# A change to a kernel

A Trainium2 kernel in Tile. Each change is traced through the code before it is run; then its result is given, and at the end why.

## The inputs

From the reference program:

~~~python
D_MODEL = 1024
BATCH = 1
SEQ = 256
DEPTH = 2
D_CONV_A = 512
CONV_A_WIDTH = 3
D_CONV_B = 512
CONV_B_WIDTH = 31
N_HEADS = 16
HEAD_DIM = 64
D_ATTN = N_HEADS * HEAD_DIM
BLOCK_Q = 128
N_GROUPS = 4
EXPERTS_PER_GROUP = 8
N_EXPERTS = N_GROUPS * EXPERTS_PER_GROUP
TOP_K = 2
D_EXPERT = 512
ROW_CHUNK = 256
LN_EPS = 1e-5
DEEPNORM_ALPHA = (2 * DEPTH) ** 0.25
DEEPNORM_BETA = (8 * DEPTH) ** -0.25
N_EVEN = (DEPTH + 1) // 2
N_ODD = DEPTH // 2
D_IN_EVEN = 3 * D_CONV_A + 2 * D_CONV_B
D_MIX_EVEN = D_CONV_A + D_CONV_B
N_HEADS_2 = D_MODEL // HEAD_DIM
MOBA_HEADS = N_HEADS_2 // 2
DIL_HEADS = N_HEADS_2 - MOBA_HEADS
MOBA_BLOCK = 256
MOBA_TOPK = 3
MOBA_QCHUNK = 16
DIL_PAIRS = ((128, 1), (512, 4), (2048, 16))
DIL_BLOCK = 128
NSA_HEADS = N_HEADS_2
NSA_GROUPS = 4
NSA_HPG = NSA_HEADS // NSA_GROUPS
NSA_CMP_LEN = 32
NSA_CMP_STRIDE = 16
NSA_CMP_HIDDEN = 2 * HEAD_DIM
NSA_SEL_BLOCK = 64
NSA_SEL_TOPN = 16
NSA_WINDOW = 512
NSA_WIN_BLOCK = 128
NSA_QCHUNK = 32
def setup_inputs(seed=0):
    out = dict(first_inputs(seed))
    for name, value in second_inputs(seed + 1).items():
        if name != "x":
            out[name + "_2"] = value
    return out
def setup_inputs(seed=0):
    import zlib
    import numpy as np
    out = dict(_drawn_inputs(seed))
    spreads = {}
    factors = {'even_conv_b_bias': 4.733,
     'even_norm_b_b': 8.0,
     'router_group_b': 8.0,
     'router_expert_b': 7.54,
     'norm_mix_2': 8.0,
     'norm_ffn_2': 5.122,
     'norm_ple_2': 200.0,
     'qn_moba_2': 8.0,
     'kn_moba_2': 8.0,
     'qn_dil_2': 8.0,
     'kn_dil_2': 8.0,
     'qn_nsa_2': 8.0,
     'kn_cmp_2': 88.179,
     'kn_slc_2': 8.0,
     'kn_win_2': 8.0,
     'cmp_k_pos_2': 8.0,
     'cmp_k_b1_2': 64.0,
     'cmp_k_b2_2': 170.788,
     'cmp_v_pos_2': 23.47,
     'cmp_v_b1_2': 200.0,
     'cmp_v_b2_2': 64.0}
    for name, (base, spread) in spreads.items():
        noise = np.random.default_rng([zlib.crc32(name.encode()), seed]).standard_normal(out[name].shape)
        drawn = base * np.exp(spread * noise) if base else spread * noise
        out[name] = jnp.asarray(drawn.astype(out[name].dtype))
    for name, factor in factors.items():
        out[name] = (out[name] * factor).astype(out[name].dtype)
    return out
~~~

## The kernel

This version passes the check below. Parts that the changes do not touch are left out, as marked.

~~~python
import heapq
from collections import deque
from contextlib import ExitStack
import numpy as np
import concourse.bass as bass
import concourse.tile as tile
from concourse import mybir
from concourse._compat import with_exitstack
F32 = mybir.dt.float32
F32R = mybir.dt.float32r
BF = mybir.dt.bfloat16
I32 = mybir.dt.int32
AF = mybir.ActivationFunctionType
OP = mybir.AluOpType
AX = mybir.AxisListType
PSUM = bass.MemoryType.PSUM
DRAM = bass.MemoryType.DRAM
SEQ = 256
D = 1024
# ... lines 20 to 23 left out
CAP = 32
NE = 32
NF = 11
LN_MIX_G, LN_MIX_B, LN_FFN_G, LN_FFN_B, NORM = 0, 2, 4, 6, 8
# ... lines 28 to 49 left out
def tile_kernel(ctx: ExitStack, tc: tile.TileContext, A, out, first=0, last=9):
    nc = tc.nc
    V, S, G, T, Q = nc.vector, nc.scalar, nc.gpsimd, nc.tensor, nc.sync
    NA, NB, NC, ND = 7, 6, 4, 3
    const = ctx.enter_context(tc.tile_pool(name="const", bufs=1))
    sm = ctx.enter_context(tc.tile_pool(name="sm", bufs=2))
    wa = ctx.enter_context(tc.tile_pool(name="wa", bufs=NA))
    hl = ctx.enter_context(tc.tile_pool(name="hl", bufs=4))
# ... lines 58 to 60 left out
    def bank():
        return psum.tile([128, 512], F32, name="ps", tag="ps")
    items, halves = [], []
    def dense(view, kind):
# ... lines 65 to 72 left out
        elif kind == "feat":
# ... lines 74 to 76 left out
        elif kind == "gate":
# ... lines 78 to 90 left out
    stage_half = {}
    moe_items = {}
    for s in range(first, last + 1):
        stage_half[s] = len(halves)
# ... lines 95 to 102 left out
        elif s in (1, 3):
            moe_items[s] = len(items)
            for e in range(NE):
# ... lines 106 to 109 left out
        elif s == 2:
# ... lines 111 to 115 left out
        elif s == 4:
# ... lines 117 to 120 left out
        elif s in (5, 8):
# ... lines 122 to 127 left out
        elif s in (6, 9):
# ... lines 129 to 131 left out
        else:
            w = A["w_in_nsa_2"][0]
            for j, n in enumerate(("k", "v")):
# ... lines 135 to 143 left out
    block2 = min([i for i, h, c in halves[stage_half[4]:]], default=0) if 4 in stage_half else \
# ... lines 145 to 151 left out
    def usable(p, i):
# ... lines 153 to 156 left out
        return p == "b" or any(s in with_c and m <= i < m + 6 * NE for s, m in moe_items.items())
# ... lines 158 to 183 left out
    for i, sh, cut in halves:
        half_uses[i] = half_uses.get(i, 0) + 1
    here = [0]
    on_pool = [False]
    begun = set()
    def split_high(n):
        while high_at[0] < min(n, len(halves)):
            j = high_at[0]
            i, (k, m), cut = halves[j]
            src = cut(take(i))
            h = hl.tile([128, 1024], F32R, name="wh", tag="h")
            l = hl.tile([128, 1024], F32R, name="wl", tag="l")
            hv, lv = [t[:, :k * m].rearrange("p (k n) -> p k n", k=k) for t in (h, l)]
            S.activation(hv, src, AF.Copy)
            split_tiles[j] = (hv, lv, src)
            high_at[0] += 1
    def split_to(n):
        split_high(n)
        while split_at[0] < min(n, len(halves)):
            j = split_at[0]
            i = halves[j][0]
            hv, lv, src = split_tiles[j]
            eng = G if on_pool[0] else V
            eng.tensor_tensor(out=lv, in0=src, in1=hv.bitcast(F32), op=OP.subtract)
            split_tiles[j] = (hv, lv)
            half_uses[i] -= 1
            if not half_uses[i]:
                done(i)
            split_at[0] += 1
    def limit(n):
        for s in (1, 3):
            if s in moe_items and s not in begun:
                n = min(n, stage_half[s])
        return n
    def half(look=0):
        j = here[0]
        split_to(limit(j + 1 + look))
# ... lines 221 to 230 left out
    def tick():
# ... lines 232 to 234 left out
        split_to(limit(here[0] + 3))
# ... lines 236 to 239 left out
    x = const.tile([128, 2, D], F32, name="x")
# ... lines 241 to 256 left out
    ident = const.tile([128, 128], F32, name="ident")
    G.affine_select(ident, ones_t, [[-1, 128]], OP.is_equal, 0.0, base=0, channel_multiplier=1)
# ... lines 259 to 261 left out
    def vector_loads(vr):
        lo, hi = (0 if first < 4 else 8), (14 if last > 3 else 8)
        for j, n in enumerate(("ln_mix_g", "ln_mix_b", "ln_ffn_g", "ln_ffn_b", "norm_mix_2", "norm_ffn_2",
# ... lines 265 to 269 left out
        def go():
            ps = bank()
            for k in range(8):
                T.transpose(ps[:, k * 14:k * 14 + hi], vr[0:hi, k * 128:(k + 1) * 128], ident[:hi, :hi])
# ... lines 274 to 287 left out
    if last > 3:
# ... lines 289 to 291 left out
    def block2_consts(ta, tb):
# ... lines 293 to 296 left out
        for j, n in enumerate(("qn_moba_2", "qn_dil_2", "qn_nsa_2", "kn_moba_2", "kn_dil_2", "kn_cmp_2",
# ... lines 298 to 303 left out
        def go():
            ps = bank()
            T.transpose(ps[:, 0:8], qrows.rearrange("p a b -> p (a b)"), ident[:8, :8])
# ... lines 307 to 322 left out
    def warm(n):
        ps = bank()
        for _ in range(n if first < 4 else 0):
            T.matmul(ps, onesb, onesb[:, None, :].to_broadcast([128, 4, 128]), start=True, stop=True)
    def mm3(ps, lh, ll, rh, rl, start, stop, **kw):
        T.matmul(ps, lh, rh, start=start, stop=False, **kw)
        T.matmul(ps, lh, rl, start=False, stop=False, **kw)
        T.matmul(ps, ll, rh, start=False, stop=stop, **kw)
    def feat_unit(xh, xl, opening=False):
        ps = bank()
# ... lines 333 to 346 left out
        ps = bank()[:, 0:256]
# ... lines 348 to 351 left out
    def tok_unit(xh, xl):
        ps = bank()
        for kh in range(2):
            h, l = half()
            for c in range(2):
                s = slice(c * 128, (c + 1) * 128)
                for kk in range(4):
                    k = kh * 4 + kk
                    mm3(ps[:, c * 256:(c + 1) * 256], xh[:, k, s], xl[:, k, s], h[:, kk, :], l[:, kk, :],
                        k == 0 and c == 0, k == 7, skip_group_check=True)
# ... lines 362 to 365 left out
    def rstd(src, eps, scale, name):
        n = src.shape[1]
        t = sm.tile([128, n], F32, name=name + "e")
        V.tensor_scalar(t, src, scale, eps, op0=OP.mult, op1=OP.add)
        r = sm.tile([128, n], F32, name=name + "r")
# ... lines 371 to 382 left out
    class Rows:
        def __init__(self, c):
            self.c = c
            self.st = sm.tile([128, 2, 6], F32, name="lnst")
            self.src = [x[:, c, n * 512:(n + 1) * 512] for n in range(2)]
        def add(self, n, ps):
            v = self.src[n]
            V.scalar_tensor_tensor(v, v, ALPHA, ps, op0=OP.mult, op1=OP.add)
            V.bn_stats(self.st[:, n, :], v)
        def take(self, n, ps):
            self.src[n] = ps
            V.bn_stats(self.st[:, n, :], ps)
        def begin(self):
# ... lines 396 to 411 stand in the diff
        for i in range(4):
            k = 4 * kq + i
            T.transpose(ps[:, i * 128:(i + 1) * 128], v[:, k * 128:(k + 1) * 128], ident)
        return ps.rearrange("p (k t) -> p k t", k=4)
    def mixer_out(yh, yl, layer):
        acc = [[bank() for _ in range(2)] for _ in range(2)]
        for u in range(4):
            h, l = half()
            for c in range(2):
                s = slice(c * 128, (c + 1) * 128)
                for k in range(4):
                    mm3(acc[c][u // 2][:, (u % 2) * 256:(u % 2) * 256 + 256], yh[:, k, s], yl[:, k, s], h[:, k, :],
                        l[:, k, :], k == 0 and u % 2 == 0, False, skip_group_check=True)
            tick()
        drain()
        split_to(limit(here[0] + 4))
        hs = [half() for _ in range(4)]
        rows_ = [Rows(c) for c in range(2)]
        for c in range(2):
            s = slice(c * 128, (c + 1) * 128)
            for q, n in ((0, 0), (0, 1), (1, 0), (1, 1)) if not c else ((0, 0), (1, 0), (0, 1), (1, 1)):
                h, l = hs[2 * q + n]
                for i in range(2):
                    k = 4 + 2 * q + i
                    mm3(acc[c][n], yh[:, k, s], yl[:, k, s], h[:, i, :], l[:, i, :], False, k == 7,
                        skip_group_check=True)
                if q:
                    rows_[c].add(n, acc[c][n])
            rows_[c].begin()
            rows_[c].end(x[:, c, :])
        give_c(2 * layer + 1)
    def conv_mix():
        with tc.tile_pool(name="cm", bufs=1, reuse_waits="tile") as cp:
# ... lines 445 to 470 left out
            V.tensor_reduce(out=i4, in_=ident.rearrange("p (s f) -> p f s", s=4), axis=AX.X, op=OP.add)
            wv = cp.tile([128, 4, 4, 8], F32, name="wv")
            G.memset(wv, 0.0)
            for c in range(2):
                for kq in range(2):
                    v = turned(c, kq)
                    s = (slice(None), slice(4 * kq, 4 * kq + 4), slice(c * 128, (c + 1) * 128))
                    S.activation(xh[s], v, AF.Copy)
                    V.tensor_tensor(out=xl[s], in0=v, in1=xh[s].bitcast(F32), op=OP.subtract)
                split_to(c + 1)
            def vecs():
                ps = bank()
                for b in range(4):
                    T.transpose(ps[:, b * 37:(b + 1) * 37], fvr[:, b * 128:(b + 1) * 128], ident[:37, :37])
                V.tensor_copy(vec.rearrange("p a b -> p (a b)"), ps[:, :148])
            def tap_rows():
                for s in range(4):
                    n = 8 - s // 3
                    for c in range(4):
                        o, v = wv[32 * s:32 * s + 32, :, c, 0:n], vec[32 * c:32 * c + 32, :, 3 + s:4 + s + 4 * (n - 1):4]
                        if c % 2:
                            S.activation(o, v, AF.Copy)
                        else:
                            V.tensor_copy(o, v)
            def tap_diag(i):
                V.tensor_tensor(out=wd[i], in0=i4[:, None, :].to_broadcast([128, 64, 32]),
                                in1=wv[:, 2 * i:2 * i + 2].rearrange("p b c q -> p (b c q)")[:, :, None]
                                .to_broadcast([128, 64, 32]), op=OP.mult)
            def shifted():
                for b in range(2):
                    ps = [bank()[:, 0:28 + SEQ] for _ in range(4)]
                    for s in range(4):
                        for c in range(4):
                            f = slice(32 * c, 32 * c + 32)
                            T.matmul(ps[c][32 * s:32 * s + 32], ident[f, f], gp[f, b, s:s + 28 + SEQ], start=True,
                                     stop=True)
                    for c in range(4):
                        if c % 2:
                            S.activation(gs[:, b, c, :], ps[c], AF.Copy)
                        else:
                            V.tensor_copy(gs[:, b, c, :], ps[c])
            def conv(i):
# ... lines 513 to 518 left out
                for b in range(2):
                    S.activation(yb[:, 2 * i + b, :], ps[:, b * SEQ:(b + 1) * SEQ], AF.Identity,
                                 bias=vec[:, 2 * i + b, 34:35])
# ... lines 522 to 540 left out
            def b_sum():
# ... lines 542 to 544 left out
                for b in range(4):
                    V.tensor_tensor(out=yb[:, b, :], in0=yb[:, b, :], in1=m[:, :256], op=OP.subtract)
                    S.activation(sq[:, b, :], yb[:, b, :], AF.Square)
            def b_stats():
                p2 = bank()
                for b in range(4):
                    for c in range(2):
                        T.matmul(p2[:, c:c + 1], sq[:, b, c * 128:(c + 1) * 128], o512[:, 0:1],
                                 start=b == 0 and c == 0, stop=b == 3, skip_group_check=True)
                kept["r"] = rstd(p2[:, 0:2], LN_EPS, 1.0, "bn")
            def b_scale():
                sd = bank()
                rc = cp.tile([128, 2, 128], F32, name="rc", tag="sg")
                V.tensor_copy(rc, kept["r"][:, :, None].to_broadcast([128, 2, 128]))
                for c in range(2):
                    T.transpose(sd[:, c * 128:(c + 1) * 128], rc[:, c, :], ident)
                for b in range(4):
                    V.tensor_tensor(out=yb[:, b, :], in0=yb[:, b, :], in1=sd[:, 0:256], op=OP.mult)
                    S.activation(yb[:, b, :], yb[:, b, :], AF.Silu, scale=vec[:, b, 35:36], bias=vec[:, b, 36:37])
            def b_split(yh, yl):
                for b in range(0, 4, 2):
                    S.activation(yh[:, 4 + b:6 + b, :], yb[:, b:b + 2, :], AF.Copy)
                    V.tensor_tensor(out=yl[:, 4 + b:6 + b, :], in0=yb[:, b:b + 2, :],
                                    in1=yh[:, 4 + b:6 + b, :].bitcast(F32), op=OP.subtract)
            for i in range(2):
                pc = feat_unit(xh, xl)
                sc = cp.tile([128, 2, SEQ], F32, name="sc", tag="sg")
                S.activation(sc, pc.rearrange("p (a b) -> p a b", a=2), AF.Copy)
# ... lines 573 to 575 left out
                for b in range(2):
                    S.activation(ya[:, b, :], ap[:, b, 0:SEQ], AF.Copy, scale=vec[:, 2 * i + b, 0:1])
# ... lines 578 to 581 left out
                if not i:
                    conv(1)
                    yh, yl = take_c(2)
                    for n, f in enumerate((b_sum, b_stats, b_scale, lambda: b_split(yh, yl))):
                        later(n + 1, f)
                pb = feat_unit(xh, xl)
                s = slice(2 * i, 2 * i + 2)
                V.tensor_tensor(out=ya, in0=ya, in1=pb.rearrange("p (a b) -> p a b", a=2), op=OP.mult)
                S.activation(yh[:, s, :], ya, AF.Copy)
                V.tensor_tensor(out=yl[:, s, :], in0=ya, in1=yh[:, s, :].bitcast(F32), op=OP.subtract)
            give_c(1)
            mixer_out(yh, yl, 0)
    rt = {}
    def router_loads(layer):
        mp = rt["pool"]
# ... lines 597 to 602 left out
        def go():
# ... lines 604 to 609 left out
            V.tensor_tensor(out=rw, in0=rw, in1=fvec[:, :, g:g + 1].to_broadcast([128, 8, 36]), op=OP.mult)
            rt.update(rw=rw, lgc=lgc)
        return go
    def router(mp):
        rw = rt["rw"]
        xt = [hl.tile([128, 4, SEQ], F32, name="xt", tag="l") for _ in range(2)]
# ... lines 616 to 618 left out
        def logits(c):
            s = slice(c * 128, (c + 1) * 128)
            for kq in range(2):
                S.activation(xt[kq][:, :, s], turned(c, kq), AF.Copy)
            warm(2)
            T.matmul(lg[c], ones_t[0:1, :], rt["lgc"], start=True, stop=False)
# ... lines 625 to 632 left out
        dt = hl.tile([128, D], F32, name="dt", tag="l")
        dsp = dt[:, 0:512].rearrange("p (c e s) -> p c e s", c=2, e=8)
# ... lines 635 to 637 left out
        def choose(c, between=None):
            b = slice(c, c + 1)
# ... lines 640 to 642 left out
            V.tensor_tensor_reduce(out=em[:, c].rearrange("p (g e) -> p g e", g=4),
                                   in0=lg[c][:, 4:36].rearrange("p (g e) -> p g e", g=4),
                                   in1=pen[:, c, :, None].to_broadcast([128, 4, 8]), scale=1.0, scalar=-3e38,
                                   op0=OP.add, op1=OP.max, accum_out=m1[:, b])
            if between:
                between()
            largest(eq1[:, c], mx1[:, b], em[:, c], m1[:, b], 32)
            V.tensor_scalar(eq2[:, c], eq1[:, c], mx1[:, b], -3.0 * BIG, op0=OP.is_equal, op1=OP.mult)
            V.tensor_tensor_reduce(out=em[:, c], in0=em[:, c], in1=eq2[:, c], scale=1.0, scalar=-3e38, op0=OP.add,
# ... lines 652 to 655 left out
        def place(c):
            q = slice(c * 32, (c + 1) * 32)
# ... lines 658 to 661 left out
            V.tensor_tensor(out=dsp[:, c, 0:4], in0=pos[:, c, 0:4, None].to_broadcast([128, 4, CAP]),
                            in1=iot[:, None, :].to_broadcast([128, 4, CAP]), op=OP.is_equal)
        def first():
            place(0)
            warm(8)
            gather_mm(pg, 0, dsp[:, 0, 0:4])
# ... lines 668 to 675 left out
        gather_mm(pg, 1, dsp[:, 1, 0:4])
        rt.update(pos=pos, first=pg, dt=dt)
        def weights():
# ... lines 679 to 685 left out
            for c in range(2):
                V.tensor_scalar(ge[:, c], lg[c][:, 0:4], gm[:, c:c + 1], None, op0=OP.subtract)
            S.activation(ge, ge, AF.Exp)
            V.tensor_reduce(out=gg, in_=ge, axis=AX.X, op=OP.add)
            V.tensor_tensor(out=m2, in0=m2, in1=m1, op=OP.subtract)
# ... lines 691 to 694 left out
            V.tensor_tensor(out=oh1, in0=oh1, in1=den[:, :, None].to_broadcast([128, 2, 32]), op=OP.mult)
            V.tensor_tensor(out=oh2, in0=oh2, in1=m2[:, :, None].to_broadcast([128, 2, 32]), op=OP.mult)
            V.tensor_tensor(out=oh1, in0=oh1, in1=oh2, op=OP.add)
            rt.update(wt=oh1, flag=flag)
        rt["weights"] = weights
    def gather_mm(ps, c, dsp):
        for k in range(8):
            T.matmul(ps[k // 4][:, k % 4 * 128:k % 4 * 128 + 128], x[:, c, k * 128:(k + 1) * 128],
                     dsp.rearrange("p e s -> p (e s)"), start=k % 4 == 0 and c == 0, stop=c == 1,
                     skip_group_check=True)
    def moe(layer):
        stage = 2 * layer + 1
        with tc.tile_pool(name="wd", bufs=ND, reuse_waits="tile") as wd, \
                tc.tile_pool(name="mg", bufs=2, reuse_waits="tile") as mg:
            pools["d"] = wd
            begun.add(stage)
# ... lines 711 to 713 left out
            base = moe_items[stage]
            acc = [bank() for _ in range(4)]
            gain, bias = fv(LN_MIX_G + layer), fv(LN_MIX_B + layer)
            xgs, y4s, hts = {}, {}, {}
            dsp = rt["dt"][:, 0:512].rearrange("p (c e s) -> p c e s", c=2, e=8)
            dwt = rt["dt"][:, 512:].rearrange("p (q t) -> p q t", q=2)
            def put(o, ps, k):
                if k < 4:
                    S.activation(o, ps, AF.Identity, scale=gain(k), bias=bias(k))
                else:
                    V.tensor_scalar(o, ps, gain(k), bias(k), op0=OP.mult, op1=OP.add)
            def gathered(g, hb, ps):
                if not hb:
                    xgs[g] = [hl.tile([128, 4, 8 * CAP], F32, name="xg", tag="h") for _ in range(2)]
# ... lines 728 to 731 left out
            def dispatch(g):
                e = 0 if g else 4
                n = 8 - e
                V.tensor_tensor(out=dsp[:, :, e:], in0=rt["pos"][:, :, 8 * g + e:8 * g + 8, None]
                                .to_broadcast([128, 2, n, CAP]),
                                in1=iot[:, None, None, :].to_broadcast([128, 2, n, CAP]), op=OP.is_equal)
            def gather(g, hb):
                ps = [bank(), bank()]
                for c in range(2):
                    gather_mm(ps, c, dsp[:, c, 4 * hb:4 * hb + 4])
                gathered(g, hb, ps)
            def weigh(g):
                V.tensor_tensor(out=dsp, in0=dsp,
                                in1=rt["wt"][:, :, 8 * g:8 * g + 8, None].to_broadcast([128, 2, 8, CAP]), op=OP.mult)
                ps = bank()
                for q in range(2):
                    for c in range(2):
# ... lines 749 to 758 stand in the diff
                        k = 2 * kq + kk
                        r = xgs[g][k // 4][:, k % 4, el * CAP:(el + 1) * CAP]
                        for j in range(4):
                            T.matmul(pu[32 * j:32 * j + 32, 0:256], r, w[:, kk, :, j, :], start=k == 0, stop=k == 7)
                    done(i)
                hs = mg.tile([128, 128], F32, name="hs")
                S.activation(hs, pu[:, 0:128], AF.Silu)
                V.tensor_tensor(out=hs, in0=hs, in1=pu[:, 128:256], op=OP.mult)
                hts[e] = hs
            def turn(e):
                ph = bank()
                T.transpose(ph[:, 0:128], hts[e], ident)
                ht = mg.tile([128, 128], F32, name="ht")
                V.tensor_copy(ht, ph[:, 0:128])
                hts[e] = ht
            def down(e):
                pd = bank()
                for jq in range(2):
                    i = base + 6 * e + 4 + jq
                    w = take(i).rearrange("p (k n) -> p k n", k=2)
                    for jj in range(2):
                        j = 2 * jq + jj
                        for c in range(4):
                            T.matmul(pd[32 * c:32 * c + 32, 0:256], hts[e][:, 32 * j:32 * j + 32],
# ... lines 783 to 798 stand in the diff
                for c in range(2):
                    for n in range(2):
                        T.matmul(acc[2 * c + n], al, x[:, c, n * 512:(n + 1) * 512], start=False, stop=False)
            def norm_rows(name):
                t = hl.tile([128, D], F32, name="lnr", tag="l")
                for j in range(2):
                    Q.dma_start(t[j:j + 1, :], A[name + ("_g", "_b")[j]][layer:layer + 1, :])
                return t
            def row_norm(t, n):
                q = slice(n * 512, (n + 1) * 512)
                for j, op in ((0, OP.mult), (1, OP.add)):
                    ps = bank()
                    T.matmul(ps, ident[0:2, j:j + 1].to_broadcast([2, 128]), t[0:2, q], start=True, stop=True)
                    for c in range(2):
                        V.tensor_tensor(out=x[:, c, q], in0=x[:, c, q], in1=ps, op=op)
            def overflow():
                pos, wt = rt["pos"], rt["wt"]
                rv = nc.values_load(rt["flag"], min_val=0, max_val=SEQ)
                with tc.If(rv > CAP):
                    V.tensor_scalar(pos, pos, float(CAP), 1.0 / ALPHA, op0=OP.is_gt, op1=OP.mult)
                    V.tensor_tensor(out=pos, in0=wt, in1=pos, op=OP.mult)
                    wo = dram.tile([2, 128, NE], F32, name="wo")
                    G.dma_start(wo.rearrange("c p e -> p c e"), pos)
                    wcol = sm.tile([128, 2, 1], F32, name="wcol")
                    xt = [hl.tile([128, 4, SEQ], F32, name="xt", tag="h") for _ in range(2)]
                    wf = hl.tile([128, 8, 128], F32, name="wf", tag="l")
                    wh = hl.tile([128, D], F32, name="wh", tag="l")
                    wdt, hh = wh[:, 0:512], wh[:, 512:768]
                    pu, py = bank(), bank()
                    for c in range(2):
                        for k in range(8):
                            T.transpose(py[:, 0:128], x[:, c, k * 128:(k + 1) * 128], ident)
                            V.tensor_copy(xt[k // 4][:, k % 4, c * 128:(c + 1) * 128], py[:, 0:128])
                    with tc.For_i(0, NE, 1) as ei:
# ... lines 833 to 837 left out
                                G.dma_start(wf, wuv[:, :, a * 512 + j * 128:a * 512 + (j + 1) * 128])
                                for k in range(8):
                                    T.matmul(pu[:, a * 256:(a + 1) * 256], wf[:, k, :], xt[k // 4][:, k % 4, :],
                                             start=k == 0, stop=k == 7)
                            S.activation(hh, pu[:, 0:256], AF.Silu)
                            V.tensor_tensor(out=hh, in0=hh, in1=pu[:, 256:512], op=OP.mult)
                            for n in range(2):
                                G.dma_start(wdt, wdv[:, j, n * 512:(n + 1) * 512])
                                for c in range(2):
                                    T.matmul(py, hh[:, c * 128:(c + 1) * 128], wdt, start=True, stop=True)
                                    o = x[:, c, n * 512:(n + 1) * 512]
                                    V.scalar_tensor_tensor(o, py, wcol[:, c, :], o, op0=OP.mult, op1=OP.add)
            gathered(0, 0, rt["first"])
            early = None
# ... lines 852 to 862 stand in the diff
                    gather(0, 1)
                    weigh(0)
                if e == 4 and early:
                    early()
                g, el = divmod(e, 8)
                if g < 3:
                    if el == 4:
                        dispatch(g + 1)
                    elif el in (5, 6):
                        gather(g + 1, el - 5)
                if e % 4 == 1 and e > 4:
                    combine(e // 4 - 1)
                if el == 2 and g:
                    weigh(g)
                if el == 7:
                    del xgs[g]
                if e == 18:
                    lnr = norm_rows("ln_mix")
                if e in (23, 24):
                    row_norm(lnr, e - 23)
                if e == 27:
# ... lines 884 to 889 stand in the diff
            down(NE - 1)
            warm(6)
# ... lines 892 to 917 stand in the diff
            else:
                lnr = norm_rows("ln_ffn")
                for n in range(2):
                    row_norm(lnr, n)
    def stick_mix():
        with tc.tile_pool(name="st", bufs=1, reuse_waits="tile") as cp, \
                tc.tile_pool(name="stw", bufs=2, reuse_waits="tile") as cw:
            xh, xl, yh, yl = take_c()
            identb = cp.tile([128, 128], BF, name="identb")
            G.affine_select(identb, ones_t, [[-1, 128]], OP.is_equal, 0.0, base=0, channel_multiplier=1)
            neg = cw.tile([128, 128], F32, name="neg", tag="kt", bufs=1)
            G.memset(neg, -BIG)
            negb = cp.tile([128, 128], BF, name="negb")
# ... lines 931 to 934 left out
            nones = none.to_broadcast([128, 128])
# ... lines 936 to 939 left out
            for c in range(2):
                vs = [turned(c, kq) for kq in range(2)]
# ... lines 942 to 944 left out
                for i in range(4):
                    S.activation(xf[0][:, i, :], vs[0][:, i, :], AF.Identity, scale=g(i), bias=b(i))
                    V.tensor_scalar(xf[1][:, i, :], vs[1][:, i, :], g(4 + i), b(4 + i), op0=OP.mult, op1=OP.add)
                for kq in range(2):
                    s = (slice(None), slice(4 * kq, 4 * kq + 4), slice(c * 128, (c + 1) * 128))
                    S.activation(xh[s], xf[kq], AF.Copy)
                    (V if c else G).tensor_tensor(out=xl[s], in0=xf[kq], in1=xh[s].bitcast(F32), op=OP.subtract)
            split_to(here[0] + 3)
# ... lines 953 to 956 left out
            def end_norm(n, op):
                v = x[:, :, n * 512:(n + 1) * 512]
                V.tensor_tensor(out=v, in0=v, in1=gb[-1][:, None, :].to_broadcast([128, 2, 512]), op=op)
            end_load("ln_ffn_g", 0)
            for i, (n, name, op) in enumerate(((0, "ln_ffn_g", OP.mult), (0, "ln_ffn_b", OP.add),
# ... lines 962 to 965 left out
            later(5, rt["prep"])
            def zmm(o, l, r, start=False, stop=False):
                T.matmul(o, l, r, start=start, stop=stop, skip_group_check=True)
            def attn(hg, qt, kt, vt):
                st = {}
                def scores(m):
                    zs = [bank()[:, 0:384] for _ in range(2)]
                    for lo in (0, 128):
                        for r in range(2):
                            q = slice(64 * r, 64 * r + 64)
                            zmm(zs[r][:, 256:384] if lo else zs[r][:, 0:256], kt[q, m, lo:lo + 128], qt[q, m, lo:],
                                start=not lo)
                    for z in zs:
                        zmm(z.rearrange("p (a t) -> p a t", a=3)[:, 0:3:2], identb,
                            negb[:, None, :].to_broadcast([128, 2, 128]))
# ... lines 981 to 983 left out
                    S.activation(sp, sp, AF.Exp, scale=-1.0)
                    S.activation(sp, sp, AF.Ln, bias=ones_t[:, 0:1])
# ... lines 986 to 988 left out
                def parts(m):
                    zs, sp = st[m]
                    sh = cw.tile([128, 2, 384], F32R, name="sh")
                    S.activation(sh, sp, AF.Copy)
                    sl = cw.tile([128, 2, 384], F32R, name="sl", tag="sp", bufs=3)
                    V.tensor_tensor(out=sl, in0=sp, in1=sh.bitcast(F32), op=OP.subtract)
# ... lines 995 to 1005 left out
                def values(m):
                    a = st[m]
                    po = bank()
                    for i in range(2):
                        for r in range(2):
                            f = slice(m * 128 + r * 64, m * 128 + r * 64 + 64)
# ... lines 1012 to 1018 left out
                    S.activation(yh[:, k, :], po[:, 0:256], AF.Copy)
                    V.tensor_tensor(out=yl[:, k, :], in0=po[:, 0:256], in1=yh[:, k, :].bitcast(F32), op=OP.subtract)
# ... lines 1021 to 1023 left out
            for hg in range(4):
                ps = feat_unit(xh, xl, not hg)
                qt = cp.tile([128, 2, SEQ], F32, name="qt")
                S.activation(qt[:, 0, :], ps[:, 0:256], AF.Copy, scale=0.125)
# ... lines 1028 to 1038 left out
    class Norm:
# ... lines 1040 to 1045 left out
        def put(self, u, alone=False):
            if u < 4:
                for k in (2 * u, 2 * u + 1):
                    if alone and u % 2:
                        V.tensor_scalar(self.h[:, k, :], xt2[:, k, :], self.g(k), None, op0=OP.mult)
                    else:
                        S.activation(self.h[:, k, :], xt2[:, k, :], AF.Copy, scale=self.g(k))
            if u:
                for k in (2 * u - 2, 2 * u - 1):
                    V.scalar_tensor_tensor(self.l[:, k, :], xt2[:, k, :], self.g(k), self.h[:, k, :].bitcast(F32),
                                           op0=OP.mult, op1=OP.subtract)
            if u == 4:
                split_to(limit(here[0] + 3))
            for v in self.squares.get(u, ()):
# ... lines 1060 to 1063 left out
                elif v == 3:
# ... lines 1065 to 1068 left out
        def stats(self):
# ... lines 1070 to 1074 left out
            self.r = rstd(ps[:, 0:2], RMS_EPS, 1.0 / D, "rms")
            self.rq = sm.tile([128, 2], F32, name="rq")
            V.scalar_tensor_tensor(self.rq, self.r, 1.0 / 64, self.r, op0=OP.mult, op1=OP.mult)
        def spread(self):
            self.rb = self.pool.tile([128, SEQ], F32, name="rb")
            ps = bank()
            for c in range(2):
                rc = self.pool.tile([128, 128], F32, name="rc", bufs=2)
                V.tensor_copy(rc, self.r[:, c:c + 1].to_broadcast([128, 128]))
                T.transpose(ps[:, c * 128:(c + 1) * 128], rc, ident)
            S.activation(self.rb, ps[:, 0:256], AF.Copy)
    def enter(norm):
        g, b = fv(LN_FFN_G + 1), fv(LN_FFN_B + 1)
        rows_ = rt.get("rows")
        if rows_ is None:
            rows_ = [hl.tile([128, D], F32, name="xn", tag="l") for _ in range(2)]
# ... lines 1091 to 1093 left out
        for c in range(2):
            vs = [turned(c, kq, rows_) for kq in range(2)]
            warm(8)
            for j in range(8):
# ... lines 1098 to 1101 left out
                elif k < 4:
                    S.activation(o, v, AF.Identity, scale=g(k), bias=b(k))
# ... lines 1104 to 1107 left out
    def leave(u, pool):
        ps = bank()
        for c in range(2):
            for m in range(2):
                T.transpose(ps[:, c * 256 + m * 128:c * 256 + m * 128 + 128],
                            xt2[:, 2 * u + m, c * 128:(c + 1) * 128], ident)
        o = pool.tile([128, 2, 256], F32, name="ot", bufs=2)
        v = ps.rearrange("p (c d) -> p c d", c=2)
        S.activation(o[:, 0, :], v[:, 0, :], AF.Copy)
# ... lines 1117 to 1120 left out
        V.tensor_tensor(out=xt2[:, 2 * u:2 * u + 2, :], in0=xt2[:, 2 * u:2 * u + 2, :],
                        in1=ps.rearrange("p (m t) -> p m t", m=2), op=OP.add)
        nxt(u)
    def feat_out(yh, yl, nxt):
        pss = [bank() for _ in range(4)]
        def part(u, h, l, c0, ks):
            for m in range(2):
                q = slice(c0 + m * 128, c0 + m * 128 + 128)
                for i, k in enumerate(ks):
                    mm3(pss[u][:, m * 256:(m + 1) * 256], h[:, i, q], l[:, i, q], yh[:, k, :], yl[:, k, :],
                        k == 0 and m == 0, k == 7, skip_group_check=True)
                if not m:
                    middle()
        for k in range(0, 8, 2):
            if k == 6:
                drain()
            for j in range(2):
                h, l = half()
                for u in (2 * j, 2 * j + 1):
                    part(u, h, l, (u % 2) * 256, (k, k + 1))
                    if k == 6:
                        add_unit(u, pss[u], nxt)
                        if u == 2:
                            split_high(limit(here[0] + 2))
# ... lines 1145 to 1147 left out
    def head_norm(pool, ps, norm, name):
# ... lines 1149 to 1151 left out
        ss = sm.tile([128, 2, 4], F32, name="hss")
        V.tensor_reduce(out=ss, in_=sq.rearrange("p (c h d) -> p c h d", c=2, h=4), axis=AX.X, op=OP.add)
        V.tensor_tensor(out=ss, in0=ss, in1=norm.rq[:, :, None].to_broadcast([128, 2, 4]), op=OP.mult)
        V.tensor_scalar(ss, ss, RMS_EPS, None, op0=OP.add)
        rr = sm.tile([128, 2, 4], F32, name="hrs")
        G.tensor_tensor(out=rr, in0=ss, in1=expo[:, 0:8].rearrange("p (c h) -> p c h", c=2), op=OP.pow)
        o = pool.tile([128, 2, 256], F32, name=name, tag="tk", bufs=2)
        def scale():
            V.tensor_tensor(out=rr, in0=rr, in1=norm.r[:, :, None].to_broadcast([128, 2, 4]), op=OP.mult)
            for c in range(2):
                V.tensor_tensor(out=o[:, c, :].rearrange("p (h d) -> p h d", h=4), in0=v[:, c],
                                in1=rr[:, c, :, None].to_broadcast([128, 4, 64]), op=OP.mult)
        return o, scale
    def turn_heads(o, perm, swap):
        ps = bank()
# ... lines 1167 to 1171 left out
    def put_q(qt, ps, gcol):
        S.activation(qt[:, 0, :], ps[:, 0], AF.Copy, scale=qgain[:, gcol:gcol + 1])
        V.tensor_scalar(qt[:, 1, :], ps[:, 1], qgain[:, gcol:gcol + 1], None, op0=OP.mult)
    def two_heads(qt, kt, n):
        bk = [bank(), bank()]
        for a, lo in ((0, 0), (n, 128)):
            for r in range(2):
                q = slice(64 * r, 64 * r + 64)
# ... lines 1180 to 1182 left out
    def scaled_values(pool, ps, r, name, **kw):
        o = pool.tile([128, 2, 256], F32, name=name, **kw)
        for c in range(2):
            S.activation(o[:, c, :], ps[:, c * 256:(c + 1) * 256], AF.Copy, scale=r[:, c:c + 1])
        return o
    def bias_load(dst, which, h0, n):
        for hf in range(2):
            S.dma_start(dst[:, :, hf * 128:(hf + 1) * 128],
                        flat(lines, (which * 16 + h0) * 512 + (1 - hf) * 128, [[1, 128], [512, n], [1, 128]]))
    PARTS = ((256, 128), (0, 256))
    class Pair:
# ... lines 1194 to 1196 left out
        def a(self):
            banks = self.scores()
            m = sm.tile([128, 2, 2], F32, name="sM", bufs=3)
            l = self.l = sm.tile([128, 2, 2], F32, name="sL", bufs=3)
            s = self.s = self.pool.tile([128, 2, 384], F32, name="sS", bufs=3)
            for r in range(2):
                for c, (a, n) in enumerate(PARTS):
                    V.tensor_tensor_reduce(out=s[:, r, a:a + n], in0=banks[r][:, self.starts[c]:self.starts[c] + n],
                                           in1=self.biases[r][:, 0:n], scale=1.0, scalar=3e38, op0=OP.add,
                                           op1=OP.min, accum_out=m[:, r, c:c + 1])
            for r in range(2):
                for c, (a, n) in enumerate(PARTS):
                    S.activation(s[:, r, a:a + n], s[:, r, a:a + n], AF.Exp, scale=-1.0, bias=m[:, r, c:c + 1],
                                 accum_out=l[:, r, c:c + 1])
        def b(self):
# ... lines 1212 to 1215 left out
            for r in range(2):
                for c, (a, n) in enumerate(PARTS):
                    V.tensor_scalar(s[:, r, a:a + n], s[:, r, a:a + n], l[:, r, c:c + 1], None, op0=OP.mult)
        def c(self):
            o = self.p = self.pool.tile([128, 2, 384], F32, name="pT", bufs=2)
            for r in range(2):
                pt = bank()
                for i, a in enumerate((256, 128, 0)):
                    T.transpose(pt[:, i * 128:(i + 1) * 128], self.s[:, r, a:a + 128], jdent)
                S.activation(o[:, r, :], pt[:, 0:384], AF.Copy)
        def d(self):
            self.values(self.p)
    def pv(po, vt, fs, p, start, stop, **kw):
        for i in range(2):
            for r in range(2):
                q = slice(64 * r, 64 * r + 64)
# ... lines 1232 to 1235 left out
    def heads_out(yh, yl, k, po):
        S.activation(yh[:, k, :], po[:, 0:256], AF.Copy)
        V.tensor_tensor(out=yl[:, k, :], in0=po[:, 0:256], in1=yh[:, k, :].bitcast(F32), op=OP.subtract)
    def ab_mix(bp, cur, nxt, sl):
        with tc.tile_pool(name="ab", bufs=1, reuse_waits="tile") as cp, \
                tc.tile_pool(name="abw", bufs=2, reuse_waits="tile") as cw:
# ... lines 1242 to 1245 left out
            def attn(hg, kt, vt, bias):
                for m in range(2):
                    def scores(m=m):
                        return two_heads(qt[:, m, :], kt[:, m, :], 256)
                    def values(p, m=m):
                        po = bank()
                        pv(po, vt, [slice(m * 128 + r * 64, m * 128 + r * 64 + 64) for r in range(2)], p, True, True)
                        heads_out(yh, yl, 2 * hg + m, po)
                    t = Pair(cw, scores, (256, 0), [bias[:, 2 * m + r, :] for r in range(2)], None, values)
# ... lines 1255 to 1262 left out
            def bias_of(hg):
                bias = cw.tile([128, 4, 256], F32, name="bias")
                bias_load(bias, 0, 4 * hg, 4)
                return bias
            bias = bias_of(0)
            for hg in range(4):
# ... lines 1269 to 1277 left out
                def turn_k(kn=kn, kt=kt, dil=dil):
                    S.activation(kt, turn_heads(kn, ident, True), AF.Copy, scale=qgain[:, 3 + dil:4 + dil])
                later(2 + (hg < 3), turn_k)
                vt = scaled_values(cw, tok_unit(xh, xl), cur.r, "vt")
                attn(hg, kt, vt, bias)
                if hg < 3:
                    bias = bias_of(hg + 1)
# ... lines 1285 to 1287 left out
    def ffn(cp, cw, i, cur, nxt, extra):
        xh, xl = cur.h, cur.l
        acc = [bank() for _ in range(4)]
        act = {}
        def down(f, after=None):
            ah, al = act.pop(f)
            if after:
                hs = [half(), half(2)]
                for u in range(4):
                    for m in range(2 * u, 2 * u + 2):
                        q = slice(m * 128, (m + 1) * 128)
                        for k in range(2):
                            h, l = hs[k]
                            mm3(acc[u][:, (m % 2) * 256:(m % 2) * 256 + 256], h[:, 0, q], l[:, 0, q], ah[:, k, :],
                                al[:, k, :], False, k == 1, skip_group_check=True)
                    add_unit(u, acc[u], after)
                after(4)
                return
            for k in range(2):
                h, l = half()
                for m in range(8):
                    q = slice(m * 128, (m + 1) * 128)
                    mm3(acc[m // 2][:, (m % 2) * 256:(m % 2) * 256 + 256], h[:, 0, q], l[:, 0, q], ah[:, k, :],
                        al[:, k, :], f == 0 and k == 0 and m % 2 == 0, False, skip_group_check=True)
                tick()
# ... lines 1313 to 1391 left out
        on_pool[0] = False
        finish(7)
        nx(4)
    def nsa_mix(bp, sl, cur, nxt):
        with tc.tile_pool(name="ns", bufs=1, reuse_waits="tile") as cp, \
                tc.tile_pool(name="nsw", bufs=2, reuse_waits="tile") as cw:
# ... lines 1398 to 1468 left out
            def bias_of(g):
                bias = cw.tile([128, 4, 256], F32, name="bias")
# ... lines 1471 to 1638 left out
    def second_block():
        nonlocal jdent, sm
        with tc.tile_pool(name="b2", bufs=1, reuse_waits="tile") as bp, tc.tile_pool(name="sm2", bufs=2) as sm:
# ... lines 1642 to 1658 left out
            if first > 3:
                with tc.tile_pool(name="b2c", bufs=1) as cp:
# ... lines 1661 to 1670 left out
            for i, base in ((0, 5), (1, 8)):
                if base == 8 and s0 <= 7 <= last:
                    cur = nsa_mix(bp, sl, cur, nxt(7))
                if s0 <= base + 1 and last >= base:
                    with tc.tile_pool(name="ff", bufs=1, reuse_waits="tile") as cp, \
                            tc.tile_pool(name="ffw", bufs=2, reuse_waits="tile") as cw:
# ... lines 1677 to 1693 left out
    with ExitStack() as es:
        if first < 4:
            rt["pool"] = es.enter_context(tc.tile_pool(name="mp", bufs=1, reuse_waits="tile"))
# ... lines 1697 to 1737 left out
~~~

## The check

Each version is built for the chip and then run in the instruction-level simulator with its race detector on. The run must end, and the outputs must be finite and agree with the reference within bounds. A version can fail by a data race, a semaphore race, a deadlock, NaN or inf, wrong values, a read of memory that it has not written, or a refusal by the build. The simulator fills memory that was never written with NaN and refuses most reads of bytes that still belong to an earlier tile. Tile gives a tile its slot at its first write; tiles of one tag take their slots in the order in which the code first writes them, while other ready work may be reordered; a deadlock over slots is found when the kernel is built. The race detector takes semaphore waits and drains, with what follows from them, as order. Queue order serves between TensorE's matmuls and transposes, except in the row-tile case below; on another engine it does not order a compute instruction's write after an earlier compute instruction's read, whatever the distance. It also counts as data races, when nothing orders them, two engines on one PSUM bank and 32-partition quadrant, reads included; two matmuls from different row tiles of one tiling mode into one bank and quadrant; and two Pool instructions in which different Q7 cores both read or both write the same 16 partitions, the cores being counted from each operand's start partition. A wait on an engine's compute instruction covers its earlier compute instructions. Most reads of SBUF or PSUM bytes last written under another tensor's name are refused, padding included.

## Change 1, to the kernel above

~~~diff
--- before.py
+++ after.py
@@ -396,16 +396,17 @@
             self.mv = sm.tile([128, 2], F32, name="lnmv")
             V.bn_aggr(self.mv, self.st)
             self.r = rstd(self.mv[:, 1:2], LN_EPS, 1.0, "ln")
-        def end(self, dst, split=False):
+        def shift(self):
+            self.nb = sm.tile([128, 1], F32, name="lnnb")
+            V.scalar_tensor_tensor(self.nb, self.mv[:, 0:1], -1.0, self.r, op0=OP.mult, op1=OP.mult)
+        def end(self, dst, scalar=0):
             mu, r = self.mv[:, 0:1], self.r
-            if split:
-                nb = sm.tile([128, 1], F32, name="lnnb")
-                V.scalar_tensor_tensor(nb, mu, -1.0, r, op0=OP.mult, op1=OP.mult)
-            V.tensor_scalar(dst[:, 0:512], self.src[0], mu, r, op0=OP.subtract, op1=OP.mult)
-            if split:
-                S.activation(dst[:, 512:], self.src[1], AF.Identity, scale=r, bias=nb)
-            else:
-                V.tensor_scalar(dst[:, 512:], self.src[1], mu, r, op0=OP.subtract, op1=OP.mult)
+            for n in range(2):
+                o = dst[:, n * 512:(n + 1) * 512]
+                if n < 2 - scalar:
+                    V.tensor_scalar(o, self.src[n], mu, r, op0=OP.subtract, op1=OP.mult)
+                else:
+                    S.activation(o, self.src[n], AF.Identity, scale=r, bias=self.nb)
     def turned(c, kq, rows=None):
         v = x[:, c, :] if rows is None else rows[c]
         ps = bank()
@@ -749,10 +750,12 @@
                         T.transpose(ps[:, q * 256 + c * 128:q * 256 + (c + 1) * 128],
                                     dsp[:, c, 4 * q:4 * q + 4, :].rearrange("p e s -> p (e s)"), ident)
                 S.activation(dwt.rearrange("p a b -> p (a b)"), ps, AF.Copy)
-            def up(e):
+            def up(e, between=()):
                 g, el = divmod(e, 8)
                 pu = bank()
                 for kq in range(4):
+                    if kq and len(between) >= kq:
+                        between[kq - 1]()
                     i = base + 6 * e + kq
                     w = take(i).rearrange("p (k a j f) -> p k a j f", k=2, a=2, j=4)
                     for kk in range(2):
@@ -783,16 +786,40 @@
                                      w[:, jj, c * 256:(c + 1) * 256], start=j == 0, stop=j == 3)
                     done(i)
                 q, ee = divmod(e, 4)
+                if e == NE - 1:
+                    y = y4s["last"] = hl.tile([128, D], F32, name="y4", tag="l")[:, 0:256]
+                    S.activation(y[:, 0:128], pd[:, 0:128], AF.Copy)
+                    V.tensor_copy(y[:, 128:256], pd[:, 128:256])
+                    return
                 if ee == 0:
                     y4s[q] = hl.tile([128, D], F32, name="y4", tag="l")
                 for c in range(4):
                     S.activation(y4s[q][32 * ee:32 * ee + 32, c * 256:(c + 1) * 256], pd[32 * c:32 * c + 32, 0:256],
                                  AF.Copy)
             def combine(q, cs=(0, 1)):
+                r = slice(0, 96 if q == 7 else 128)
                 for c in cs:
                     for n in range(2):
-                        T.matmul(acc[2 * c + n], dwt[:, q % 2, c * 128:(c + 1) * 128],
-                                 y4s[q][:, n * 512:(n + 1) * 512], start=q == 0, stop=q == 7)
+                        T.matmul(acc[2 * c + n], dwt[r, q % 2, c * 128:(c + 1) * 128],
+                                 y4s[q][r, n * 512:(n + 1) * 512], start=q == 0, stop=q == 7)
+            def weigh_last():
+                dt = rt["dt"]
+                for c in range(2):
+                    V.tensor_copy(dt[:, c * 256:c * 256 + 128].rearrange("p (a s) -> p a s", a=4),
+                                  dsp[:, c, 7:8, :].to_broadcast([128, 4, CAP]))
+                ps = bank()
+                for c in range(2):
+                    T.transpose(ps[:, c * 128:(c + 1) * 128], dt[:, c * 256:c * 256 + 128], ident)
+                S.activation(dt[:, 0:256], ps[:, 0:256], AF.Copy)
+            def combine_last():
+                dt, y = rt["dt"], y4s["last"]
+                for i, cs in enumerate(((0, 1, 2, 3), (1, 0, 3, 2))):
+                    for c in cs:
+                        t = c % 2 ^ i
+                        r = slice(32 * c, 32 * c + 32)
+                        T.matmul(acc[2 * t + c // 2][:, c % 2 * 256:c % 2 * 256 + 256],
+                                 dt[r, t * 128:(t + 1) * 128], y[r, :], start=False, stop=True,
+                                 skip_group_check=True)
             def residual():
                 al = mg.tile([128, 128], F32, name="al", tag="hs")
                 V.tensor_scalar(al, ident, ALPHA, None, op0=OP.mult)
@@ -852,11 +879,14 @@
             if last > 3 and layer == 0:
                 early = block2_consts(*[hl.tile([128, D], F32, name="consts", tag="l") for _ in range(2)])
             for e in range(NE):
-                up(e)
+                if e < NE - 1:
+                    up(e)
+                else:
+                    up(e, [lambda: down(e - 1), lambda: None, lambda: combine(NE // 4 - 1)])
                 if e == 0:
                     dispatch(0)
                     rt["weights"]()
-                else:
+                elif e < NE - 1:
                     down(e - 1)
                 turn(e)
                 if e == 1:
@@ -884,6 +914,8 @@
                     overflow()
                 if e == 28:
                     residual()
+                if e == 27:
+                    weigh_last()
                 if e == 29 and layer == 0 and last > 1:
                     rt["prep"] = router_loads(1)
             warm(4)
@@ -892,26 +924,28 @@
             dst = [x[:, c, :] for c in range(2)] if last == stage or stage == 1 else \
                 [hl.tile([128, D], F32, name="xn", tag="h") for _ in range(2)]
             r = [Rows(c) for c in range(2)]
-            for c in range(2):
-                combine(NE // 4 - 1, (c,))
+            combine_last()
             del pools["d"]
             while "d" in free:
                 free.remove("d")
+            ahead = stage_half.get(stage + 1, 0) + stage // 3 + 1
             if last > stage:
-                on_pool[0] = True
-                split_to(stage_half[stage + 1] + 1)
+                split_high(ahead)
                 if layer == 0:
                     nc.scalar.preload_act_table_set("natural_log_exp_and_others")
             for n in range(2):
                 r[0].take(n, acc[n])
             r[0].begin()
             r[1].take(0, acc[2])
-            r[0].end(dst[0], True)
+            r[0].shift()
+            r[0].end(dst[0], 2)
             r[1].take(1, acc[3])
             r[1].begin()
-            r[1].end(dst[1], True)
-            if stage == 3 and last > stage:
-                split_to(stage_half[stage + 1] + 2)
+            r[1].shift()
+            r[1].end(dst[1], 1)
+            if last > stage:
+                on_pool[0] = True
+                split_to(ahead)
             rt["rows"] = dst
             if last > stage:
                 on_pool[0] = False
~~~

### Trace

1. The diff, hunk by hunk.
 - `Rows`: `shift` makes `self.nb` (pool `sm`, tag `lnnb`, [128,1]). `end(dst, scalar)` puts the last `scalar` halves on ScalarE.
 - `up(e, between)`: calls may run before the weight quarters kq = 1, 2, 3.
 - `down(31)`: `pd` goes to a new `y4` tile (pool `hl`, tag `l`), columns 0:256, all 128 partitions, in two copies.
 - `combine`: q = 7 contracts over partitions 0:96.
 - `weigh_last`: rewrites `dt[:, 0:128]` and `dt[:, 256:384]`, does two transposes into one bank, then writes `dt[:, 0:256]`.
 - `combine_last`: eight matmuls with K = 32 at partitions 32c into the four `acc` banks.
 - Loop: `down(30)` and `combine(7)` move inside `up(31)`; `weigh_last()` runs at e = 27.
 - Tail: `combine_last()` replaces two `combine` calls; `split_high(ahead)` comes before the norms and `split_to(ahead)` after them.

2. `Rows`. Does `end` read an `nb` that was never written? With `scalar=0` (`rows_[c].end(x[:, c, :])` in `mixer_out`), n = 0, 1 are both below 2, so `nb` is untouched. In the MoE tail `r[0].shift()` stands before `r[0].end(dst[0], 2)` and `r[1].shift()` before `r[1].end(dst[1], 1)`. ACTIVATE computes scale·in + bias = r·v − mu·r, the same value as (v − mu)·r. `r` and `nb` are [128,1] pointers in SBUF and the source is PSUM, which ScalarE may read. Closed.

3. `up(31)`. `between` has three entries. kq = 1 calls `between[0]`, `down(30)`; kq = 2 calls the no-op; kq = 3 calls `combine(7)`. The lambdas read `e` at call time, when it is still 31, so `down(e - 1)` is `down(30)`. `hts[30]` was set by `turn(30)`. PSUM: four `acc` banks, `pu`, and `pd` make six, within the eight banks. The loop skips its own `down(e - 1)` at 31, so expert 30 is done once. Closed.

4. `combine(7)` with 96 rows. Experts 28, 29 and 30 fill `y4s[7][0:96]`, since `ee` = 0, 1, 2 write partitions 32ee. Rows 96:128 are never written, and `r = slice(0, 96)` does not read them. `dwt[:, 1]` comes from `weigh(3)` at e = 26, and nothing printed rewrites columns 512 and up afterwards. Expert 31 is left out here and must come from `combine_last`. Closed.

5. `weigh_last`. Is `dsp` still intact at e = 27? `dispatch(3)` ran at e = 20, its gathers at 21 and 22, and `weigh(3)` at e = 26; `g < 3` allows no later dispatch. For c = 0 the source is columns 224:256 and the destination 0:128; for c = 1 the source is 480:512 and the destination 256:384. These are disjoint, and the first destination leaves the second source alone. The copy replicates expert 31's 32 slots four times. After the transpose, `dt[32a + s, t*128 + token]` is the weight of slot s for the token in half t. The ScalarE write of `dt[:, 0:256]` follows transposes that read `dt[:, 0:128]`; it is one tile, so Tile's tracking orders it. Closed.

6. `down(31)` and slots. `pd[32c:32c+32, 0:256]` holds output columns 256c onward, and `y` keeps the partitions. Both copies read one PSUM bank from two engines; Tile serializes same-bank accesses of two engines. Tag `l` holds `dt`, `y4s[7]` and the new `y4`, possibly `y4s[6]` until `combine(6)` at e = 29: at most four, which is `bufs=4`. Closed.

7. `combine_last` values. `c % 2 ^ i` parses as `(c % 2) ^ i`. The destination is `acc[2 * t + c // 2]`, columns `c % 2 * 256`, which is output chunk c of token half t. All eight (c, t) pairs occur once. `start=False` adds where the bits are set, and `combine(0)` set every column of each bank. Values are right if the writes land in order.

8. `combine_last` order. Each matmul has K = 32 with operands starting at partition 32c, so its row tile is c. Issue list (row tile → bank, columns):
 - i = 0: 0 → acc[0], 0:256; 1 → acc[2], 256:512; 2 → acc[1], 0:256; 3 → acc[3], 256:512.
 - i = 1: 1 → acc[0], 256:512; 0 → acc[2], 0:256; 3 → acc[1], 256:512; 2 → acc[3], 0:256.
 So acc[0] takes row tile 0 and then row tile 1, four instructions later, across all four quadrants (128 output partitions). The same holds for the other three banks.

9. Does anything order the pair on acc[0]? Both are TensorE writes. The columns are disjoint, but the rule goes by bank and quadrant. The Trainium skill's PSUM page states that two TensorE writes from different row tiles of one tiling mode into one bank × quadrant raise the collision error, and that software must synchronize them. Tile gives two TensorE instructions queue order only, which is not enough across row tiles; its advice is a separate PSUM tile for each row tile. The check repeats both rules. The list `(1, 0, 3, 2)` only spaces the pairs apart.

10. Could an intervening instruction supply a wait? Between the first and fifth matmuls stand only three other K = 32 matmuls. Their operands `dt` and `y` were ready before the first matmul, or the first already waited for them: matmul one reads all its rows after the ScalarE and VectorE copies of `y`. No new wait on another engine's reply to matmul one can arise, since no engine acts between them. No K = 128 matmul lies between either. By contrast `shifted` gives each row tile c its own `ps[c]`. The pair is unordered on every schedule.

11. Against `combine(7)`: K = 96 does not fit a 32-row tile, so its tiling mode is different, and `warm(6)` and other matmuls come between. This is not the clause that bites.

12. Tail. Stage 1 gives `ahead` = `stage_half[2]` + 1, stage 3 `stage_half[4]` + 2. For stage 3, two `wh` tiles are written first, then two `xn` tiles: four of tag `h`, and `bufs=4`. The `wl` tiles are first written in `split_to`, after `combine_last`, when `dt` and both `y4` tiles have had their last use. `on_pool` is set before `split_to` and reset afterwards. `split_tiles` holds three-element entries until then. No cycle is seen.

13. Weighing. Slots, values, liveness and operand legality close. The one fault is certain: in `combine_last`, row tiles 0 and 1 both write acc[0] (likewise 1 and 0 in acc[2], 2 and 3 in acc[1] and acc[3]) with nothing but queue order between them. It is met first in the layer-0 MoE tail. The forecast is a data race on a PSUM bank.

Verdict before the run: it fails with a data race (chance of passing: 8 in 100).

### Result

The version failed with a data race.

~~~text
PsumBankConflict: PSUM bank conflict (core 0): PE WRITE(ps_1509) and the earlier PE WRITE(ps_1509) both use PSUM bank 2, partitions 0-31, and nothing orders them: the earlier instruction is PE instruction #2724 and engine PE is only synchronized with PE instructions through #2711. PSUM collision: two Tensor Engine matmuls from different row tiles (stationary operands at SBUF partitions 0 and 32, tiling mode 32x128) write the same PSUM bank quadrant (partitions 0-127 and 0-127) without ordering. The PE array runs different row tiles of one tiling mode concurrently; on trn2 this is NRT error 1004 (PSUM_COLLISION) at 4 or more fp32 columns per matmul and silently wrong sums at 1-2 columns.
Prior Instruction I-4404 :  PE Matmult wait:S[DVE_49]>=304 out=[dt.float32@ps_1509_set:[[512, 128], [1, 256]]] in=[dt.float32@y4_4392_set:[[1024, 32], [1, 256]], dt.float32@dt_1394_set:[[1024, 32], [1, 128]]] start_tensor_calc=False stop_tensor_calc=True tile_size=(32, 128) tile_position=(0, 0) 
Current Instruction I-4408 :  PE Matmult out=[dt.float32@ps_1509_set+256:[[512, 128], [1, 256]]] in=[dt.float32@y4_4392_set+32768:[[1024, 32], [1, 256]], dt.float32@dt_1394_set+32768:[[1024, 32], [1, 128]]] start_tensor_calc=False stop_tensor_calc=True tile_size=(32, 128) tile_position=(32, 0)  update:S[PE_49]+=11
~~~

## Trying a fix

Steps 8 to 10 found this: I-4404 (row tile 0, columns 0:256) and I-4408 (row tile 1, `+256`; `+32768` is 32 rows of 1024) both write `ps_1509`, so `acc[0]`. A repair must give each `acc` bank a single row tile; placing both chunks on one tile's partitions supplies that.

~~~diff
--- before.py
+++ after.py
@@ -788,7 +788,12 @@
                 q, ee = divmod(e, 4)
                 if e == NE - 1:
-                    y = y4s["last"] = hl.tile([128, D], F32, name="y4", tag="l")[:, 0:256]
-                    S.activation(y[:, 0:128], pd[:, 0:128], AF.Copy)
-                    V.tensor_copy(y[:, 128:256], pd[:, 128:256])
+                    y = y4s["last"] = hl.tile([128, D], F32, name="y4", tag="l")[:, 0:512]
+                    for c in range(4):
+                        n = c // 2
+                        o, v = y[32 * n:32 * n + 32, c % 2 * 256:c % 2 * 256 + 256], pd[32 * c:32 * c + 32, 0:256]
+                        if n:
+                            V.tensor_copy(o, v)
+                        else:
+                            S.activation(o, v, AF.Copy)
                     return
                 if ee == 0:
@@ -814,10 +819,8 @@
             def combine_last():
                 dt, y = rt["dt"], y4s["last"]
-                for i, cs in enumerate(((0, 1, 2, 3), (1, 0, 3, 2))):
-                    for c in cs:
-                        t = c % 2 ^ i
-                        r = slice(32 * c, 32 * c + 32)
-                        T.matmul(acc[2 * t + c // 2][:, c % 2 * 256:c % 2 * 256 + 256],
-                                 dt[r, t * 128:(t + 1) * 128], y[r, :], start=False, stop=True,
+                for t in range(2):
+                    for n in range(2):
+                        r = slice(32 * n, 32 * n + 32)
+                        T.matmul(acc[2 * t + n], dt[r, t * 128:(t + 1) * 128], y[r, :], start=False, stop=True,
                                  skip_group_check=True)
             def residual():
~~~

Each `acc` bank now gets one K = 32 matmul over 512 columns: row tile 0 serves acc[0] and acc[2], row tile 1 acc[1] and acc[3]. `dt` already repeats the weights at partitions 0 and 32. The four copies move 32 partitions as the older `y4s` copies did; no tile is added. Rows 64:128 of `y` stay unwritten and unread. The remaining risk is a fault later in the tail that the race hid, such as slots around `split_high(ahead)`. Chance of passing: 83 in 100.

The patched version passed the check.

The run confirms the repair in the simulator: every `acc` bank takes `combine_last`'s write from a single row tile, and no second fault shows; the patched version was not run on a chip. "A repair must give each `acc` bank a single row tile" is too strong: a real wait between the two tiles would also do. The patch cures the fault but gives up the spread over four row tiles; `weigh_last` still fills `dt` rows 64:128, now unread.

## Why change 1 failed

The deciding rule stands in the Trainium skill's PSUM page: two TensorE writes from different row tiles of one tiling mode into one bank and quadrant collide unless software orders them. Before the change, `combine(7)` contracted all 128 partitions, so no two row tiles met. The page gives error 1004 at four or more columns; these writes have 256. Whether they would overlap on a chip was not measured.

The trace in hindsight. Steps 8 to 10 decided it and hold. The patched version keeps `up(31)` with its calls, `combine(7)` over 96 rows, `weigh_last`, the changed `Rows` code and the `ahead` splitting, so its pass supports steps 2 to 5 and 12 in the simulator. Steps 6 and 7 are supported only in part, since their copies and matmuls were regrouped. Step 3's eight banks rested on the chip's total, because the pool's own line is left out; step 6's slot count did not weigh other tag `l` tiles, such as any in the left-out `router_loads` body, though the build found no deadlock. The message does not name the layer that step 13 claims.

To carry over. When a change splits a contraction into matmuls on smaller row tiles, list the row tile, PSUM bank and quadrant of each. Two row tiles of one tiling mode that share a bank and quadrant need a real wait or an explicit drain between them, or separate PSUM tiles, whatever their columns or spacing in the queue; regrouping the operands so that one row tile serves the whole bank also removes the conflict.
